# A change to a kernel

A Trainium2 kernel in Tile for eight cores. Each change is traced through the code before it is run; then its result is given, and at the end why.

## The inputs

From the reference program:

~~~python
D_MODEL = 2048
BATCH = 1
SEQ = 256
DEPTH = 2
HEAD_DIM = 128
HA = 8
GA = 2
RA = HA // GA
HB = 8
WIN = 128
BLK = 128
GRID_W = 64
NA_KH = 8
NA_KW = 16
ROT_DIM = HEAD_DIM // 4
ROPE_THETA = 500000.0
D_FF = 5632
CONV_W = 3
EPS = 1e-6
NEG_INF = -1e30
QA_W = HA * HEAD_DIM
KA_W = GA * HEAD_DIM
QB_W = HB * HEAD_DIM
IN_SIZES = (QA_W, KA_W, KA_W, QB_W, QB_W, QB_W, D_MODEL, D_MODEL)
IN_COLS = QA_W + 2 * KA_W + 3 * QB_W + 2 * D_MODEL
kernel_name = "hybrid_window_gqa_neighbourhood_convffn_adaln"
_drawn_inputs = setup_float32
def setup_float32(seed: int = 0) -> dict:
    key = jax.random.key(0)
    ks = jax.random.split(key, 22)
    def nrm(k, shape, scale):
        return jax.random.normal(k, shape, jnp.float32) * scale
    L, D = DEPTH, D_MODEL
    return {
        "x": nrm(ks[0], (BATCH, SEQ, D), 1.0),
        "c": nrm(ks[1], (BATCH, D), 1.0),
        "ada_w": nrm(ks[2], (L, D, 6 * D), 0.5 * D ** -0.5),
        "ada_b": nrm(ks[3], (L, 6 * D), 0.02),
        "norm_mix": 1.0 + nrm(ks[4], (L, D), 0.05),
        "norm_ffn": 1.0 + nrm(ks[5], (L, D), 0.05),
        "w_in": nrm(ks[6], (L, D, IN_COLS), D ** -0.5),
        "qn_a": 1.0 + nrm(ks[7], (L, HEAD_DIM), 0.05),
        "kn_a": 1.0 + nrm(ks[8], (L, HEAD_DIM), 0.05),
        "qn_b": 1.0 + nrm(ks[9], (L, HEAD_DIM), 0.05),
        "kn_b": 1.0 + nrm(ks[10], (L, HEAD_DIM), 0.05),
        "sink_a": nrm(ks[11], (L, HA), 1.0),
        "rel_bias_b": nrm(ks[12], (L, HB, 2 * NA_KH - 1, 2 * NA_KW - 1), 0.5),
        "w_proj_a": nrm(ks[13], (L, QA_W, D), QA_W ** -0.5),
        "w_proj_b": nrm(ks[14], (L, QB_W, D), QB_W ** -0.5),
        "w_out": nrm(ks[15], (L, D, D), D ** -0.5),
        "w_up": nrm(ks[16], (L, D, 2 * D_FF), D ** -0.5),
        "conv_w": nrm(ks[17], (L, CONV_W, 2 * D_FF), CONV_W ** -0.5),
        "conv_b": nrm(ks[18], (L, 2 * D_FF), 0.02),
        "w_down": nrm(ks[19], (L, D_FF, D), D_FF ** -0.5),
    }
def setup_float32(seed=0):
    import zlib
    import numpy as np
    out = dict(_drawn_inputs(seed))
    spreads = {}
    factors = {'norm_mix': 8.0,
     'qn_a': 8.0,
     'kn_a': 8.0,
     'qn_b': 8.0,
     'kn_b': 8.0,
     'sink_a': 8.0,
     'conv_b': 7.016}
    for name, (base, spread) in spreads.items():
        noise = np.random.default_rng([zlib.crc32(name.encode()), seed]).standard_normal(out[name].shape)
        drawn = base * np.exp(spread * noise) if base else spread * noise
        out[name] = __import__('jax').numpy.asarray(drawn.astype(out[name].dtype))
    for name, factor in factors.items():
        out[name] = (out[name] * factor).astype(out[name].dtype)
    return out
def setup_inputs():
    return {k: jnp.asarray(v).astype(jnp.bfloat16) for k, v in setup_float32(0).items()}
~~~

## The kernel

This version passes the check below. Parts that the changes do not touch are left out, as marked.

~~~python
from collections import deque
from contextlib import ExitStack
import ml_dtypes
import numpy as np
import concourse.bass as bass
import concourse.tile as tile
from concourse import mybir
A = mybir.AluOpType
AF = mybir.ActivationFunctionType
F32 = mybir.dt.float32
F32R = mybir.dt.float32r
F16 = mybir.dt.float16
U16 = mybir.dt.uint16
BF = mybir.dt.bfloat16
X = mybir.AxisListType.X
ENG = mybir.EngineType
ALL = [list(range(8))]
EPS = 1e-6
NEG = -1e30
FF = 5632
FC = 704
HALF = ((0, 128), (128, 128))
def input_shard_spec():
    c8 = ("core_a", "core_b", "hbm")
    return {
        "norm_mix": (None, c8),
        "norm_ffn": (None, c8),
        "w_proj_a": (None, None, c8),
        "w_proj_b": (None, None, c8),
        "w_out": (None, None, c8),
        "w_down": (None, c8, None),
    }
# ... lines 33 to 55 left out
    flag = np.zeros((2, 128, 2))
# ... lines 57 to 62 left out
def kernel(tc, ins, outs):
# ... lines 64 to 72 left out
    V = nc.vector
    with tc.sbuf_pool(name="const", bufs=1) as cp, tc.sbuf_pool(name="wts", bufs=1) as wp, \
            tc.sbuf_pool(name="work", bufs=1) as sp, tc.psum_pool(name="ps", bufs=1) as pp, \
            tc.tile_pool(name="dr", bufs=1, space=bass.MemoryType.DRAM) as dp, \
            tc.manual_schedule():
        def bank(tag="a", bufs=5):
            return pp.tile([128, 512], F32, name="pt_" + tag, tag=tag, bufs=bufs)
        def small():
            return bank("s", 2)
        def work(shape, dt, tag, bufs=2):
            return sp.tile(list(shape), dt, name=tag, tag=tag, bufs=bufs)
        def const(shape, dt, name):
            return cp.tile(list(shape), dt, name=name)
        dmas = []
        depth = [8]
        def load(dst, src):
            d = nc.sync.dma_start(out=dst, in_=src)
            if len(dmas) >= depth[0]:
                tc.add_manual_dep(d.ins, dmas[-depth[0]].ins.name,
                                  mybir.DependencyInfo(mybir.DependencyClass.Sync, mybir.DependencyReason.DATA),
                                  reason="queue depth")
            dmas.append(d)
        def ring(shape):
            return wp.tile(list(shape), BF, name="ring", tag="ring", bufs=12)
        fillers = deque()
        def fill(n):
            while n > 0 and fillers:
                try:
                    next(fillers[0])
                    n -= 1
                except StopIteration:
                    fillers.popleft()
        def drain(g):
            while g in fillers:
                fill(1)
        def filler(g):
            fillers.append(g)
            return g
# ... lines 111 to 117 left out
        flag = const([128, 2], F32, "flag")
        maskt = work([128, 512], BF, "PT", 2)
        snk = const([1, 4], BF, "snk")
        tabpad = work([15, 4, 128], BF, "P", 2)
        tabd = dp.tile([15, 4, 128], BF, name="tabd")
        xb = work([128, 2, 256], BF, "P", 2)
        def ada_tile():
            return wp.tile([128, 8, 256], BF, name="ada", tag="ada", bufs=4)
        D = nc.scalar.dma_start
        D(out=rc16[:], in_=ins["c"][0].rearrange("(k p) -> k p", p=128))
        D(out=cb[:], in_=nc.inline_tensor(b_np, name="tab_b")[:, :])
# ... lines 129 to 135 left out
        def ada_load(l, parts):
            for part in parts:
                for h in range(2):
                    w = ada_tile()
                    for q in range(2):
                        k0 = 8 * h + 4 * q
                        load(w[:, 4 * q:4 * q + 4, :],
                             ins["ada_w"][l][128 * k0:128 * k0 + 512, bass.ds(pid * 256 + part * 2048, 256)].rearrange(
                                 "(k p) c -> p k c", p=128))
                    adaw[l, part, h] = w
        ada_load(0, (1, 0))
        D(out=cf[:], in_=nc.inline_tensor(f_np, name="tab_f")[:, :])
# ... lines 148 to 150 left out
        D(out=r256[12:14, :], in_=ins["norm_mix"][:, :])
        D(out=r256[14:16, :], in_=ins["norm_ffn"][:, :])
# ... lines 153 to 168 left out
        ps = small()
# ... lines 170 to 185 left out
        def small_loads():
            for i, n in enumerate(("qn_a", "kn_a", "qn_b", "kn_b")):
                D(out=r128[2 * i:2 * i + 2, :], in_=ins[n][:, :])
            D(out=flag[:], in_=nc.inline_tensor(flag_np, name="tab_flag")[bass.ds(apid // 4, 1)].rearrange("o p f -> (o p) f"))
            D(out=xb[:], in_=ins["x"][0, :, bass.ds(apid * 256, 256)].rearrange("(t p) c -> p t c", p=128))
            for l in range(2):
                D(out=tabpad[:, 2 * l:2 * l + 2, 48:79],
                  in_=ins["rel_bias_b"][l, bass.ds((apid % 4) * 2, 2)].rearrange("h r c -> r h c"))
            D(out=snk[:].rearrange("o (l h) -> o l h", l=2),
              in_=ins["sink_a"][:, bass.ds((apid % 4) * 2, 2)].unsqueeze(0))
            D(out=trig[:].rearrange("p a t -> p (a t)"),
              in_=nc.inline_tensor(trig_np, name="tab_trig")[bass.ds(apid // 4, 1)].rearrange("o p f -> (o p) f"))
            D(out=maskt[:], in_=nc.inline_tensor(mask_np, name="tab_mask")[bass.ds(apid // 4, 1)].rearrange("o p f -> (o p) f"))
            for l in range(2):
                D(out=r704[3 * l:3 * l + 3],
                  in_=ins["conv_w"][l].rearrange("t (h c) -> t h c", h=2)[:, :, bass.ds(apid * FC, FC)])
            D(out=r704[6:8], in_=ins["conv_b"][:, :].rearrange("l (h c) -> l h c", h=2)[:, :, bass.ds(apid * FC, FC)])
        def bias_loads():
            nc.gpsimd.dma_start(out=tabd[:], in_=tabpad[:])
            for i in range(4):
                for rt in range(4):
                    src = bass.AP(tabd.tensor, tabd[:].offset + (4 + rt) * 512 + 128 * i, [[1, 64], [512, 4], [1, 64]])
                    D(out=brev[64 * (rt % 2):64 * (rt % 2) + 64, i, rt // 2, :].rearrange("p (i c) -> p i c", i=4), in_=src)
        small_loads()
        def bcast(ps, off, col, blocks):
            o = off
            for b, m in enumerate(blocks):
                if m == 1:
                    mm(ps[:, o:o + 1], ones[0:1, :], col[0:1, b:b + 1], start=True, stop=True)
                else:
                    dg = work([128, 128], F32, "diag")
                    V.tensor_scalar(dg[0:m, 0:m], ident[0:m, 0:m], col[0:m, b:b + 1], None, A.mult)
                    mm(ps[:, o:o + m], ones[0:m, :], dg[0:m, 0:m], start=True, stop=True)
                o += m
        pre = work([128, 256], F32, "pre")
        xT = work([128, 2, 256], F32, "xT")
        g1all = const([128, 8, 4], F32, "g1all")
        def modcol(l):
            if l not in mods:
                mods[l] = work([128, 6, 2], F32, "mod")
            return mods[l]
        def ada_gen(l, *parts):
            mod = modcol(l)
            s = bank("ada", 1)
            n = 0
            for z, part in enumerate(parts):
# ... lines 232 to 245 left out
        def gfac(l, part, base):
            g = work([128, 2], F32, "gfac")
            V.tensor_scalar(g[:], modcol(l)[:, part, :], 1.0, None, A.add)
            V.tensor_tensor(g[:], g[:], p256[:, :, base + l], A.mult)
            return g
        class Exchange:
            count = 0
            def __init__(self, dsts):
                self.es = ExitStack()
                self.dsts = dsts
                self.cc = self.es.enter_context(tc.collective(
                    replica_groups=ALL, shared_outs=[d[:] for d in dsts], sems=len(dsts),
                    stream=("even", "odd")[Exchange.count % 2]))
                Exchange.count += 1
                self.left = len(dsts)
            def send(self, i, src, pattern="R p f -> S p R f", how="repeat"):
                d = self.dsts[i]
                inc = self.cc.remote_dma_broadcast_einops(d[:], src, remote_sem=self.cc.sems[i], **{how: pattern})
                self.cc.wait_inc(self.cc.sems[i], inc, acquire=[d[:]])
                self.left -= 1
                if not self.left:
                    self.es.close()
                return d
# ... lines 269 to 273 left out
        ps = small()
# ... lines 275 to 302 left out
        brev = work([128, 4, 2, 256], BF, "ag", 5)
        koff = [((ppid + 6) // 8) * ((ppid * -1 + 11) // 8), (ppid + 6) // 8]
        def load_kc(dst, src, nk):
            for h in range(0, nk, 4):
                load(dst[:, h:h + 4, :], src[128 * h:128 * h + 512].rearrange("(k p) c -> p k c", p=128))
        def load_layer(l):
            w = {}
            f, r4 = pid // 4, pid % 4
            W = ins["w_in"][l]
            offs = dict(q=pid * 256 + f * 512, k=f * 1536 + f * r4 * 256 + 1024, v=f * 2304 + f * r4 * 256 + 1280,
                        ga=pid * 256 + 4608, gb=pid * 256 + 6656)
            def win(n):
                w[n] = ring([128, 16, 256])
                load_kc(w[n], W[:, bass.ds(offs[n], 256)], 16)
# ... lines 317 to 359 left out
            w["dn"] = dn
            return w
        def norm_dsts():
            return [work([128, 8, 258], F16, "ag", 5), work([128, 8, 256], F16, "ag", 5), work([8, 256], F32, "rows", 2)]
        class Norm:
            def __init__(self, x, g, sh, xc, first):
                self.x, self.g, self.sh, self.xc, self.first = x, g, sh, xc, first
                self.sq, self.msgs = [], []
            def make(self, t):
                msg = work([128, 2, 129 - t], F16, "msg", 2)
                for j in range(2):
                    V.scalar_tensor_tensor(msg[:, j, 1 - t:129 - t], self.x[:, j, 128 * t:128 * t + 128], self.g[:, j:j + 1],
                                           pre[:, 128 * t:128 * t + 128], A.mult, A.mult)
                    if t == 0:
                        V.tensor_copy(msg[:, j, 0:1], self.sh[:, j:j + 1])
                sq = work([128, 2, 128], F32R, "w1", 6)
                act(sq[:], self.x[:, :, 128 * t:128 * t + 128], AF.Square)
                self.sq.append(sq)
                self.msgs.append(msg)
            def send(self, t):
                self.xc.send(self.first + t, self.msgs[t][:].rearrange("p j t -> p (j t)"))
            def row(self):
                s = small()
                for t in range(2):
                    for j in range(2):
                        mm(s[0:1, 128 * t:128 * t + 128], onesr[:, 0:1], self.sq[t][:, j, :], start=t == 0 and j == 0,
                           stop=t == 1 and j == 1)
                row = work([1, 256], F32, "row", 1)
                V.scalar_tensor_tensor(row[:], s[0:1, 0:256], 256 * EPS, pre2[:], A.add, A.mult)
                self.xc.send(self.first + 2, row[:], "R p f -> S (R p) f")
        def recv_post(rows):
            s = small()
            mm(s[:, 0:256], ones[0:8, :], rows[:], start=True, stop=True)
            post = work([128, 256], F32, "post", 2)
            act(post[:], s[:, 0:256], AF.Ln, scale=1.0 / 2048)
            act(post[:], post[:], AF.Exp, scale=-0.5)
            return post
        def next_pre(post):
            npre, npre2 = work([128, 256], F32, "pre"), work([1, 256], F32, "pre2")
            V.tensor_tensor(npre[:], post[:], pre[:], A.mult)
            V.tensor_scalar(npre[:], npre[:], 1.0, None, A.min)
            V.tensor_tensor(npre2[:], npre[0:1, :], npre[0:1, :], A.mult)
            return npre, npre2
        def half_mm(ps, wt, c0, R, t, k):
            if t == 0:
                mm(ps[:, 0:129], wt[:, k, c0:c0 + 128], R[0][:, k // 2, 129 * (k % 2):129 * (k % 2) + 129], start=k == 0, stop=False)
            else:
                mm(ps[:, 129:257], wt[:, k, c0:c0 + 128], R[1][:, k // 2, 128 * (k % 2):128 * (k % 2) + 128], start=False,
                   stop=k == 15)
        def rec(ps, post, dst):
            V.tensor_tensor(dst, ps[:, 1:257], post[:], A.mult)
            c = work([128, 1], F32, "ccol", 8)
            V.tensor_copy(c[:], ps[:, 0:1])
            return c
        post = None
        R = None
        for l in range(2):
            if l == 0:
                w = load_layer(0)
            if l == 0:
                H = work([128, 16, 256], F16, "H", 2)
                HL = work([128, 16, 256], F16, "H", 2)
            def proj(wt, j, ps):
                for k in range(16):
                    if l == 0:
                        mm(ps[:, 1:257], wt[:, k, 128 * j:128 * j + 128], H[:, k, :], start=k == 0, stop=k == 15)
                    else:
                        for t in range(2):
                            half_mm(ps, wt, 128 * j, R, t, k)
                    yield
            v = work([128, 2, 256], F16, "v", 1)
            G = [work([128, 2, 256], F16, "gate%d" % j, 1) for j in range(2)]
            def v_gen():
                vT = work([128, 2, 256], F16, "P", 2)
                for i in range(2):
                    ps = bank()
                    yield from proj(w["v"], i, ps)
                    if l:
                        y = work([128, 256], F32, "w1", 6)
                        c = rec(ps, post, y[:])
                        act(vT[:, i, :], y[:], AF.Identity, bias=c[:])
                    else:
                        V.tensor_copy(vT[:, i, :], ps[:, 1:257])
                    yield
                yield
                ps = bank()
                for kt in range(2):
                    for i in range(2):
                        mm(ps[:, 256 * kt + 128 * i:256 * kt + 128 * i + 128], vT[:, i, 128 * kt:128 * kt + 128], ident16[:],
                           start=True, stop=True)
                V.tensor_copy(v[:].rearrange("p t c -> p (t c)"), ps[:])
                yield
            def gate_gen(j, b):
                ps = bank()
                yield from proj(w[("ga", "gb")[b]], j, ps)
                e = work([128, 256], F32, "w1", 6)
                if l:
                    V.tensor_tensor(e[:], ps[:, 1:257], post[:], A.mult)
                    c = work([128, 1], F32, "ccol", 8)
                    V.tensor_scalar(c[:], ps[:, 0:1], -1.0, None, A.mult)
                    act(e[:], e[:], AF.Exp, scale=-1.0, bias=c[:])
                else:
                    act(e[:], ps[:, 1:257], AF.Exp, scale=-1.0)
                act(e[:], e[:], AF.Ln, bias=1.0)
                act(G[j][:, b, :], e[:], AF.Exp, scale=-1.0)
                yield
            class Chain:
                def __init__(self, c, bks):
                    self.c, self.bks = c, bks
                def start(self):
                    g = qkg[:, self.c:self.c + 1]
                    self.sq = work([128, 512], F32R, "w2", 4)
                    self.qg = work([128, 512], F32, "qn", 2)
                    if l == 0:
                        act(self.sq[:], self.bks[0][:], AF.Square)
                        act(self.qg[:], self.bks[0][:], AF.Identity, scale=g)
                    else:
                        qf = work([128, 512], F32, "w2", 4)
                        cs_ = []
                        for i in range(2):
                            cs_.append(rec(self.bks[i], post, qf[:, 256 * i:256 * i + 256]))
                        cg = []
                        for i in range(2):
                            x_ = work([128, 1], F32, "ccol", 8)
                            V.tensor_tensor(x_[:], cs_[i][:], g, A.mult)
                            cg.append(x_)
                        for i in range(2):
                            z = slice(256 * i, 256 * i + 256)
                            act(self.sq[:, z], qf[:, z], AF.Square, bias=cs_[i][:])
                        for i in range(2):
                            z = slice(256 * i, 256 * i + 256)
                            act(self.qg[:, z], qf[:, z], AF.Identity, scale=g, bias=cg[i][:])
                def mid(self):
                    self.ss, self.s3 = small(), small()
                    mm(self.ss[:], onesr[:], self.sq[:], start=True, stop=True)
                    mm(self.s3[0:32, :], rot, self.qg[0:32, :], start=True, stop=True)
                def fin(self):
                    rr = work([128, 512], F32, "w2", 4)
                    act(rr[:], self.ss[:], AF.Ln, bias=epsc[:], scale=1.0 / 128)
                    act(rr[:], rr[:], AF.Exp, scale=-0.5)
                    qg = self.qg
                    q3 = qg[0:32].rearrange("p (h t) -> p h t", h=2)
                    t = work([32, 2, 256], F32, "w2", 4)
                    bc = lambda a: a.unsqueeze(1).broadcast_to([32, 2, 256])
                    V.tensor_tensor(q3, q3, bc(trig[:, 0, :]), A.mult)
                    V.tensor_tensor(t[:], self.s3[0:32].rearrange("p (h t) -> p h t", h=2), bc(trig[:, 1, :]), A.mult)
                    V.tensor_tensor(q3, q3, t[:], A.add)
                    qh = work([128, 512], F16, "qh", 2)
                    ql = None
                    if l == 0:
                        ql = work([128, 512], F16, "ql", 2)
                        V.tensor_tensor(qg[:], qg[:], rr[:], A.mult)
                        act(qh[:], qg[:], AF.Copy)
                        V.tensor_tensor(ql[:], qg[:], qh[:], A.subtract)
                    else:
                        V.tensor_tensor(qh[:], qg[:], rr[:], A.mult)
                    return qh, ql
            fill_order = [v_gen()] + ([ada_gen(0, 3)] if l == 0 else []) + [gate_gen(j, b) for b in range(2) for j in range(2)] + \
                [ada_gen(l, 4)]
            vg, gg = fill_order[0], fill_order[-5:-1]
            if l == 0:
                Kb, Qb = bank(), bank()
                def qk_mm(bk, wt, k):
                    for i in range(2):
                        for s_, src in enumerate((H, HL)):
                            mm(bk[:, 256 * i:256 * i + 256], wt[:, k, 128 * i:128 * i + 128], src[:, k, :],
                               start=k == 0 and i == 0 and s_ == 0, stop=k == 15 and i == 1 and s_ == 1)
                for k in range(16):
                    h32 = work([128, 256], F32, "w1", 6)
                    act(h32[:], xn[k // 4][:, k % 4, :], AF.Identity, bias=g1all[:, k // 2, 2 + k % 2:3 + k % 2],
                        scale=g1all[:, k // 2, k % 2:k % 2 + 1])
                    V.tensor_copy(H[:, k, :], h32[:])
                    V.tensor_tensor(HL[:, k, :], h32[:], H[:, k, :], A.subtract)
                    qk_mm(Kb, w["k"], k)
                bias_loads()
                ps = small()
                mm(ps[:, 0:8], r128[:], identb[0:8, 0:8], start=True, stop=True)
                mm(ps[:, 8:12], onesb[0:1, :], snk[:], start=True, stop=True)
                pc = const([128, 12], F32, "pc")
                V.tensor_copy(pc[:], ps[:, 0:12])
                qkg = const([128, 4], F32, "qkg")
                V.tensor_scalar(qkg[:], pc[:, 0:4], flag[:, 0:1], None, A.mult)
                V.scalar_tensor_tensor(qkg[:], pc[:, 4:8], flag[:, 1:2], qkg[:], A.mult, A.add)
                V.tensor_scalar(qkg[:, 0:2], qkg[:, 0:2], float(128 ** -0.5), None, A.mult)
                chk, chq = Chain(2, [Kb]), Chain(0, [Qb])
                chk.start()
# ... lines 546 to 553 left out
                    filler(g)
                kh, kl = chk.fin()
                chq.start()
                fill(8)
                chq.mid()
                snkc = const([128, 4], F32, "snkc")
                nflag = const([128, 1], F32, "nflag")
                cw = const([128, 11, 8], F32, "cw")
                qh, ql = chq.fin()
                V.tensor_scalar(nflag[:], flag[:, 1:2], NEG, None, A.mult)
                V.tensor_scalar(snkc[:], pc[:, 8:12], flag[:, 0:1], nflag[:], A.mult, A.add)
                bmask = const([128, 4, 2, 256], BF, "bmask")
                for i in range(4):
                    V.scalar_tensor_tensor(bmask[:, i].rearrange("p t k -> p (t k)"), brev[:, i].rearrange("p t k -> p (t k)"),
                                           flag[:, 1:2], maskt[:], A.mult, A.add)
                drain(vg)
                ps = small()
                for i in range(4):
# ... lines 572 to 575 left out
                mm(ps[:, 80:88], r704[:, 1, 576:704], identb[0:8, 0:8], start=True, stop=True)
                mm(ps[:, 88:96], r704[:, 1, 448:576], identb[0:8, 0:8], start=True, stop=True)
                mm(ps[0:64, 72:80], r704[:, 0, 640:704], identb[0:8, 0:8], start=True, stop=True)
                cwf = cw[:].rearrange("p a b -> p (a b)")
                psx = bank()
                for j in range(2):
                    for t in range(2):
                        mm(psx[:, 256 * j + 128 * t:256 * j + 128 * t + 128], xb[:, t, 128 * j:128 * j + 128], identb,
                           start=True, stop=True)
                act(xT[:].rearrange("p j t -> p (j t)"), psx[:], AF.Copy)
                V.tensor_copy(cwf[:, 0:72], ps[:, 0:72])
                V.tensor_copy(cwf[:, 80:88], ps[:, 80:88])
                V.tensor_copy(cwf[0:64, 72:80], ps[0:64, 72:80])
                V.tensor_copy(cwf[64:128, 72:80], ps[64:128, 88:96])
            else:
                bks = [bank() for _ in range(4)]
                for t in range(2):
                    for i in range(4):
                        for k in range(16):
                            half_mm(bks[i], w["kq"[i // 2]], 128 * (i % 2), R, t, k)
                        if t == 1 and i == 1:
                            post = recv_post(R[2])
                            chk, chq = Chain(3, bks[0:2]), Chain(1, bks[2:4])
                            chk.start()
                chk.mid()
                for g in fill_order:
                    filler(g)
                chq.start()
                fill(10)
                kh, kl = chk.fin()
                chq.mid()
                fill(8)
                qh, ql = chq.fin()
                pre, pre2 = next_pre(post)
                drain(vg)
                fill(6)
            prods = [(qh, kh)] if l else [(qh, kh), (qh, kl), (ql, kh)]
            def scores(t):
                S = bank()
                for i in range(2):
                    dst = S[:, 256 * i:256 * i + 256]
                    mm(dst, revb, bmask[:, 2 * l + i, 1 - t, :], start=True, stop=False)
                    for z, (a_, b_) in enumerate(prods):
                        mm(dst, a_[:, 256 * i + 128 * t:256 * i + 128 * t + 128], b_[:, bass.ds(koff[i] * 256, 256)],
                           start=False, stop=z == len(prods) - 1)
                m = work([128, 2], F32, "mx")
                V.tensor_reduce(m[:], S[:].rearrange("p (t k) -> p t k", t=2), X, A.max)
                V.tensor_tensor(m[:], m[:], snkc[:, 2 * l:2 * l + 2], A.max)
                nm = work([128, 2], F32, "nm")
                V.tensor_scalar(nm[:], m[:], -1.0, None, A.mult)
                es = work([128, 2], F32, "es")
                V.tensor_tensor(es[:], snkc[:, 2 * l:2 * l + 2], m[:], A.subtract)
                sm = work([128, 2], F32, "sm")
                P = work([128, 512], F16, "P")
                for i in range(2):
                    act(P[:, 256 * i:256 * i + 256], S[:, 256 * i:256 * i + 256], AF.Exp, bias=nm[:, i:i + 1],
                        accum_out=sm[:, i:i + 1])
                act(es[:], es[:], AF.Exp)
                V.tensor_tensor(sm[:], sm[:], es[:], A.add)
                V.reciprocal(sm[:], sm[:])
                for i in range(2):
                    V.tensor_scalar(P[:, 256 * i:256 * i + 256], P[:, 256 * i:256 * i + 256], sm[:, i:i + 1], None, A.mult)
                return P
            def transp(P):
                ps = bank()
                for i in range(2):
                    for kt in range(2):
                        c = 256 * i + 128 * kt
                        mm(ps[:, c:c + 128], P[:, c:c + 128], ident16[:], start=True, stop=True)
                PT = work([128, 512], F16, "PT", 2)
                V.tensor_copy(PT[:], ps[:])
                return PT
            xo = Exchange([work([128, 8, 256], F16, "ag", 5) for _ in range(2)])
            def attend(PT, t):
                ps = bank()
                for i in range(2):
                    for kt in range(2):
                        mm(ps[:, 128 * i:128 * i + 128], v[:, kt, bass.ds(koff[i] * 128, 128)],
                           PT[:, 256 * i + 128 * kt:256 * i + 128 * kt + 128], start=kt == 0, stop=kt == 1)
                o = work([128, 256], F16, "snd", 2)
                V.tensor_copy(o[:], ps[:, 0:256])
                return xo.send(t, o[:])
            P0 = scores(0)
            fill(4)
            P1 = scores(1)
            fill(14)
            T0 = transp(P0)
            fill(6)
            O = [attend(T0, 0)]
            T1 = transp(P1)
            fill(6)
            O.append(attend(T1, 1))
            for g in gg:
                drain(g)
            M = []
            xm = Exchange([work([128, 8, 256], F16, "ag", 5) for _ in range(2)])
            for t in range(2):
                m = work([128, 2, 128], F16, "snd", 2)
                for j in range(2):
                    ps = bank()
                    for b in range(2):
                        for q in range(8):
                            mm(ps[:, 128 * b:128 * b + 128], w["pr"][:, 8 * b + q, 128 * j:128 * j + 128],
                               O[t][:, 4 * b + q // 2, 128 * (q % 2):128 * (q % 2) + 128], start=q == 0, stop=q == 7)
                    y = work([128, 2, 128], F32, "w1", 6)
                    V.tensor_tensor(y[:], ps[:, 0:256].rearrange("p (b t) -> p b t", b=2), G[j][:, :, 128 * t:128 * t + 128],
                                    A.mult)
                    V.tensor_tensor(m[:, j, :], y[:, 0, :], y[:, 1, :], A.add)
                M.append(xm.send(t, m[:].rearrange("p j t -> p (j t)")))
            fill(1000)
            g2 = gfac(l, 4, 14)
            x1 = work([128, 2, 256], F32, "xT")
            RF = norm_dsts()
            xh = Exchange(RF)
            nm_ = Norm(x1, g2, modcol(l)[:, 3, :], xh, 0)
            for t, (t0, n) in enumerate(HALF):
                ps = bank()
                for k in range(16):
                    for j in range(2):
# ... lines 695 to 697 left out
                for j in range(2):
                    V.scalar_tensor_tensor(x1[:, j, t0:t0 + n], ps[:, 128 * j:128 * j + 128], modcol(l)[:, 2, j:j + 1],
                                           xT[:, j, t0:t0 + n], A.mult, A.add)
                nm_.make(t)
                nm_.send(t)
            filler(ada_gen(l, 5))
            fill(1000)
            nm_.row()
            aT = work([128, 6, 256], BF, "aT", 1)
            def unit(ps):
                y = work([128, 256], F32, "w1", 6)
                return y, rec(ps, post, y[:])
            def shift(u):
                act(u[0][:], u[0][:], AF.Identity, bias=u[1][:])
            def conv1(u, ch, d):
                act(d, u[0][:], AF.Identity, bias=cw[:, ch, 6 + l:7 + l], scale=cw[:, ch, 3 * l + 1:3 * l + 2])
            def conv2(u, ch, d):
                V.scalar_tensor_tensor(d[:, 1:256], u[0][:, 0:255], cw[:, ch, 3 * l:3 * l + 1], d[:, 1:256], A.mult, A.add)
                V.scalar_tensor_tensor(d[:, 0:255], u[0][:, 1:256], cw[:, ch, 3 * l + 2:3 * l + 3], d[:, 0:255], A.mult, A.add)
            def silu(src, m):
                sg = work([128, 256], F32, "w1", 6)
                act(sg[0:m], src, AF.Exp, scale=-1.0)
                act(sg[0:m], sg[0:m], AF.Ln, bias=1.0)
                act(sg[0:m], sg[0:m], AF.Exp, scale=-1.0)
                return sg
            def gated(us, i):
                cv = work([128, 2, 256], F32, "w2", 4)
                for h in range(2):
                    shift(us[h])
                    conv1(us[h], 2 * i + h, cv[:, h, :])
                for h in range(2):
                    conv2(us[h], 2 * i + h, cv[:, h, :])
                sg = silu(cv[:, 0, :], 128)
                V.tensor_tensor(cv[:, 1, :], cv[:, 0, :], cv[:, 1, :], A.mult)
                V.tensor_tensor(aT[:, i, :], sg[:], cv[:, 1, :], A.mult)
            def up_mm(ps, wt, c0, t):
                for k in range(16):
                    half_mm(ps, wt, c0, RF, t, k)
            bks = [bank() for _ in range(4)]
            for t in range(2):
                for i, ps in enumerate(bks):
                    up_mm(ps, w["up"][i % 2], 128 * (i // 2), t)
            post = recv_post(RF[2])
            us = [unit(ps) for ps in bks]
            for i in range(2):
                gated(us[2 * i:2 * i + 2], i)
            for i in range(2):
                us = []
                for h in range(2):
                    ps = bank()
                    for t in range(2):
                        up_mm(ps, w["up"][2 + h], 128 * i, t)
                    us.append(unit(ps))
                gated(us, 2 + i)
            class Pair:
                def __getitem__(self, ix):
                    return w["up"][4 + ix[1] // 8][ix[0], ix[1] % 8, ix[2]]
            def last(q):
                ps = bank()
                for t in range(2):
                    up_mm(ps, Pair(), 128 * q, t)
                u = unit(ps)
                d = work([128, 2, 256], F32, "w2", 4)
                shift(u)
                conv1(u, 8 + q, d[:, 0, :])
                conv2(u, 8 + q, d[:, 0, :])
                return d
            da = last(0)
            sa = silu(da[:, 0, :], 128)
            db = last(1)
            sb = silu(db[0:64, 0, :], 64)
            V.tensor_tensor(sa[:], sa[:], da[:, 0, :], A.mult)
            vt = work([128, 256], F32, "w1", 6)
            V.tensor_copy(vt[0:64], db[64:128, 0, :])
            V.tensor_tensor(sb[0:64], sb[0:64], db[0:64, 0, :], A.mult)
            dc = last(2)
            V.tensor_copy(vt[64:128], dc[0:64, 0, :])
            V.tensor_copy(dc[0:64, 1, :], dc[64:128, 0, :])
            V.tensor_tensor(aT[:, 4, :], sa[:], vt[:], A.mult)
            V.tensor_tensor(aT[0:64, 5, :], sb[0:64], dc[0:64, 1, :], A.mult)
            pre, pre2 = next_pre(post)
            x2 = work([128, 2, 256], F32, "xT")
            E = [work([128, 8, 256], BF, "ag", 5) for _ in range(2)]
            if l == 0:
                nxt = norm_dsts()
            else:
                nxt = [work([128, 8, 256], BF, "ag", 5) for _ in range(2)]
            xe = Exchange(E + nxt)
            Dall = work([128, 2, 8, 256], BF, "H", 2)
            def down(t):
                def part(ps, r, ks):
                    for k in ks:
                        m = 128 if k < 5 else 64
                        for j in range(2):
                            mm(ps[:, 128 * j:128 * j + 128], w["dn"][k][0:m, 256 * r + 128 * j:256 * r + 128 * j + 128],
                               aT[0:m, k, 128 * t:128 * t + 128], start=k == 0 and j == 0, stop=k == 5 and j == 1)
                    if ks[-1] == 5:
                        if r % 2:
                            act(Dall[:, t, r, :], ps[:, 0:256], AF.Copy)
                        else:
                            V.tensor_copy(Dall[:, t, r, :], ps[:, 0:256])
# ... lines 799 to 855 left out
~~~

## The check

Each version is built for the chip and then run in the instruction-level simulator with its race detector on. The run must end, and the outputs must be finite and agree with the reference within bounds. A version can fail by a data race, a semaphore race, a deadlock, NaN or inf, wrong values, a read of memory that it has not written, or a refusal by the build. The simulator fills memory that was never written with NaN and refuses most reads of bytes that still belong to an earlier tile. Tile gives a tile its slot at its first write; tiles of one tag take their slots in the order in which the code first writes them, while other ready work may be reordered; a deadlock over slots is found when the kernel is built.

## Change 1, to the kernel above

~~~diff
--- before.py
+++ after.py
@@ -205,7 +205,7 @@
             for i in range(4):
                 for rt in range(4):
                     src = bass.AP(tabd.tensor, tabd[:].offset + (4 + rt) * 512 + 128 * i, [[1, 64], [512, 4], [1, 64]])
-                    D(out=brev[64 * (rt % 2):64 * (rt % 2) + 64, i, rt // 2, :].rearrange("p (i c) -> p i c", i=4), in_=src)
+                    nc.gpsimd.dma_start(out=brev[64 * (rt % 2):64 * (rt % 2) + 64, i, rt // 2, :].rearrange("p (i c) -> p i c", i=4), in_=src)
         small_loads()
         def bcast(ps, off, col, blocks):
             o = off
@@ -372,7 +372,7 @@
                                            pre[:, 128 * t:128 * t + 128], A.mult, A.mult)
                     if t == 0:
                         V.tensor_copy(msg[:, j, 0:1], self.sh[:, j:j + 1])
-                sq = work([128, 2, 128], F32R, "w1", 6)
+                sq = work([128, 2, 128], F32R, "w1", 4)
                 act(sq[:], self.x[:, :, 128 * t:128 * t + 128], AF.Square)
                 self.sq.append(sq)
                 self.msgs.append(msg)
@@ -429,30 +429,29 @@
                     yield
             v = work([128, 2, 256], F16, "v", 1)
             G = [work([128, 2, 256], F16, "gate%d" % j, 1) for j in range(2)]
+            vT = work([128, 2, 256], F16, "P", 2)
             def v_gen():
-                vT = work([128, 2, 256], F16, "P", 2)
                 for i in range(2):
                     ps = bank()
                     yield from proj(w["v"], i, ps)
                     if l:
-                        y = work([128, 256], F32, "w1", 6)
+                        y = work([128, 256], F32, "w1", 4)
                         c = rec(ps, post, y[:])
                         act(vT[:, i, :], y[:], AF.Identity, bias=c[:])
                     else:
                         V.tensor_copy(vT[:, i, :], ps[:, 1:257])
                     yield
-                yield
+            def v_turn():
                 ps = bank()
                 for kt in range(2):
                     for i in range(2):
                         mm(ps[:, 256 * kt + 128 * i:256 * kt + 128 * i + 128], vT[:, i, 128 * kt:128 * kt + 128], ident16[:],
                            start=True, stop=True)
-                V.tensor_copy(v[:].rearrange("p t c -> p (t c)"), ps[:])
-                yield
+                act(v[:].rearrange("p t c -> p (t c)"), ps[:], AF.Copy)
             def gate_gen(j, b):
                 ps = bank()
                 yield from proj(w[("ga", "gb")[b]], j, ps)
-                e = work([128, 256], F32, "w1", 6)
+                e = work([128, 256], F32, "w1", 4)
                 if l:
                     V.tensor_tensor(e[:], ps[:, 1:257], post[:], A.mult)
                     c = work([128, 1], F32, "ccol", 8)
@@ -468,13 +467,13 @@
                     self.c, self.bks = c, bks
                 def start(self):
                     g = qkg[:, self.c:self.c + 1]
-                    self.sq = work([128, 512], F32R, "w2", 4)
+                    self.sq = work([128, 512], F32R, "w2", 3)
                     self.qg = work([128, 512], F32, "qn", 2)
                     if l == 0:
                         act(self.sq[:], self.bks[0][:], AF.Square)
                         act(self.qg[:], self.bks[0][:], AF.Identity, scale=g)
                     else:
-                        qf = work([128, 512], F32, "w2", 4)
+                        qf = work([128, 512], F32, "w2", 3)
                         cs_ = []
                         for i in range(2):
                             cs_.append(rec(self.bks[i], post, qf[:, 256 * i:256 * i + 256]))
@@ -494,12 +493,12 @@
                     mm(self.ss[:], onesr[:], self.sq[:], start=True, stop=True)
                     mm(self.s3[0:32, :], rot, self.qg[0:32, :], start=True, stop=True)
                 def fin(self):
-                    rr = work([128, 512], F32, "w2", 4)
+                    rr = work([128, 512], F32, "w2", 3)
                     act(rr[:], self.ss[:], AF.Ln, bias=epsc[:], scale=1.0 / 128)
                     act(rr[:], rr[:], AF.Exp, scale=-0.5)
                     qg = self.qg
                     q3 = qg[0:32].rearrange("p (h t) -> p h t", h=2)
-                    t = work([32, 2, 256], F32, "w2", 4)
+                    t = work([32, 2, 256], F32, "w2", 3)
                     bc = lambda a: a.unsqueeze(1).broadcast_to([32, 2, 256])
                     V.tensor_tensor(q3, q3, bc(trig[:, 0, :]), A.mult)
                     V.tensor_tensor(t[:], self.s3[0:32].rearrange("p (h t) -> p h t", h=2), bc(trig[:, 1, :]), A.mult)
@@ -525,7 +524,7 @@
                             mm(bk[:, 256 * i:256 * i + 256], wt[:, k, 128 * i:128 * i + 128], src[:, k, :],
                                start=k == 0 and i == 0 and s_ == 0, stop=k == 15 and i == 1 and s_ == 1)
                 for k in range(16):
-                    h32 = work([128, 256], F32, "w1", 6)
+                    h32 = work([128, 256], F32, "w1", 4)
                     act(h32[:], xn[k // 4][:, k % 4, :], AF.Identity, bias=g1all[:, k // 2, 2 + k % 2:3 + k % 2],
                         scale=g1all[:, k // 2, k % 2:k % 2 + 1])
                     V.tensor_copy(H[:, k, :], h32[:])
@@ -554,18 +553,23 @@
                     filler(g)
                 kh, kl = chk.fin()
                 chq.start()
+                bmask = const([128, 4, 2, 256], BF, "bmask")
+                for i in range(4):
+                    nc.gpsimd.tensor_scalar(bmask[:, i].rearrange("p t k -> p (t k)"), brev[:, i].rearrange("p t k -> p (t k)"),
+                                            flag[:, 1:2], None, A.mult)
+                    nc.gpsimd.tensor_tensor(bmask[:, i].rearrange("p t k -> p (t k)"), bmask[:, i].rearrange("p t k -> p (t k)"),
+                                            maskt[:], A.add)
                 fill(8)
                 chq.mid()
+                fill(9)
                 snkc = const([128, 4], F32, "snkc")
                 nflag = const([128, 1], F32, "nflag")
-                cw = const([128, 11, 8], F32, "cw")
+                cw = const([128, 11, 10], F32, "cw")
                 qh, ql = chq.fin()
                 V.tensor_scalar(nflag[:], flag[:, 1:2], NEG, None, A.mult)
                 V.tensor_scalar(snkc[:], pc[:, 8:12], flag[:, 0:1], nflag[:], A.mult, A.add)
-                bmask = const([128, 4, 2, 256], BF, "bmask")
-                for i in range(4):
-                    V.scalar_tensor_tensor(bmask[:, i].rearrange("p t k -> p (t k)"), brev[:, i].rearrange("p t k -> p (t k)"),
-                                           flag[:, 1:2], maskt[:], A.mult, A.add)
+                fill(9)
+                drain(vg)
                 drain(vg)
                 ps = small()
                 for i in range(4):
@@ -576,17 +580,21 @@
                 mm(ps[:, 80:88], r704[:, 1, 576:704], identb[0:8, 0:8], start=True, stop=True)
                 mm(ps[:, 88:96], r704[:, 1, 448:576], identb[0:8, 0:8], start=True, stop=True)
                 mm(ps[0:64, 72:80], r704[:, 0, 640:704], identb[0:8, 0:8], start=True, stop=True)
-                cwf = cw[:].rearrange("p a b -> p (a b)")
                 psx = bank()
                 for j in range(2):
                     for t in range(2):
                         mm(psx[:, 256 * j + 128 * t:256 * j + 128 * t + 128], xb[:, t, 128 * j:128 * j + 128], identb,
                            start=True, stop=True)
                 act(xT[:].rearrange("p j t -> p (j t)"), psx[:], AF.Copy)
-                V.tensor_copy(cwf[:, 0:72], ps[:, 0:72])
-                V.tensor_copy(cwf[:, 80:88], ps[:, 80:88])
-                V.tensor_copy(cwf[0:64, 72:80], ps[0:64, 72:80])
-                V.tensor_copy(cwf[64:128, 72:80], ps[64:128, 88:96])
+                psv = ps[:, 0:96].rearrange("p (a b) -> p a b", b=8)
+                V.tensor_copy(cw[:, 0:9, 0:8], psv[:, 0:9, :])
+                V.tensor_copy(cw[:, 10, 0:8], psv[:, 10, :])
+                V.tensor_copy(cw[0:64, 9, 0:8], psv[0:64, 9, :])
+                V.tensor_copy(cw[64:128, 9, 0:8], psv[64:128, 11, :])
+                for z in range(2):
+                    wsum = cw[:, :, 8 + z]
+                    V.tensor_tensor(wsum, cw[:, :, 3 * z], cw[:, :, 3 * z + 1], A.add)
+                    V.tensor_tensor(wsum, wsum, cw[:, :, 3 * z + 2], A.add)
             else:
                 bks = [bank() for _ in range(4)]
                 for t in range(2):
@@ -606,9 +614,9 @@
                 chq.mid()
                 fill(8)
                 qh, ql = chq.fin()
+                drain(vg)
+                fill(9)
                 pre, pre2 = next_pre(post)
-                drain(vg)
-                fill(6)
             prods = [(qh, kh)] if l else [(qh, kh), (qh, kl), (ql, kh)]
             def scores(t):
                 S = bank()
@@ -658,7 +666,8 @@
             P0 = scores(0)
             fill(4)
             P1 = scores(1)
-            fill(14)
+            fill(18)
+            v_turn()
             T0 = transp(P0)
             fill(6)
             O = [attend(T0, 0)]
@@ -677,7 +686,7 @@
                         for q in range(8):
                             mm(ps[:, 128 * b:128 * b + 128], w["pr"][:, 8 * b + q, 128 * j:128 * j + 128],
                                O[t][:, 4 * b + q // 2, 128 * (q % 2):128 * (q % 2) + 128], start=q == 0, stop=q == 7)
-                    y = work([128, 2, 128], F32, "w1", 6)
+                    y = work([128, 2, 128], F32, "w1", 4)
                     V.tensor_tensor(y[:], ps[:, 0:256].rearrange("p (b t) -> p b t", b=2), G[j][:, :, 128 * t:128 * t + 128],
                                     A.mult)
                     V.tensor_tensor(m[:, j, :], y[:, 0, :], y[:, 1, :], A.add)
@@ -704,32 +713,29 @@
             fill(1000)
             nm_.row()
             aT = work([128, 6, 256], BF, "aT", 1)
-            def unit(ps):
-                y = work([128, 256], F32, "w1", 6)
-                return y, rec(ps, post, y[:])
-            def shift(u):
-                act(u[0][:], u[0][:], AF.Identity, bias=u[1][:])
-            def conv1(u, ch, d):
-                act(d, u[0][:], AF.Identity, bias=cw[:, ch, 6 + l:7 + l], scale=cw[:, ch, 3 * l + 1:3 * l + 2])
-            def conv2(u, ch, d):
-                V.scalar_tensor_tensor(d[:, 1:256], u[0][:, 0:255], cw[:, ch, 3 * l:3 * l + 1], d[:, 1:256], A.mult, A.add)
-                V.scalar_tensor_tensor(d[:, 0:255], u[0][:, 1:256], cw[:, ch, 3 * l + 2:3 * l + 3], d[:, 0:255], A.mult, A.add)
+            def unit(ps, ch):
+                u = work([128, 258], F32, "u", 4)
+                V.tensor_tensor(u[:, 1:257], ps[:, 1:257], post[:], A.mult)
+                V.tensor_scalar(u[:, 0:258:257], ps[:, 0:1].broadcast_to([128, 2]), -1.0, None, A.mult)
+                b = work([128, 1], F32, "ccol", 8)
+                V.scalar_tensor_tensor(b[:], ps[:, 0:1], cw[:, ch, 8 + l:9 + l], cw[:, ch, 6 + l:7 + l], A.mult, A.add)
+                d = work([128, 256], F32, "d", 5)
+                act(d[:], u[:, 1:257], AF.Identity, bias=b[:], scale=cw[:, ch, 3 * l + 1:3 * l + 2])
+                return u, ch, d
+            def taps(x_):
+                u, ch, d = x_
+                V.scalar_tensor_tensor(d[:], u[:, 0:256], cw[:, ch, 3 * l:3 * l + 1], d[:], A.mult, A.add)
+                V.scalar_tensor_tensor(d[:], u[:, 2:258], cw[:, ch, 3 * l + 2:3 * l + 3], d[:], A.mult, A.add)
+                return d
             def silu(src, m):
-                sg = work([128, 256], F32, "w1", 6)
+                sg = work([128, 256], F32, "w1", 4)
                 act(sg[0:m], src, AF.Exp, scale=-1.0)
                 act(sg[0:m], sg[0:m], AF.Ln, bias=1.0)
                 act(sg[0:m], sg[0:m], AF.Exp, scale=-1.0)
                 return sg
-            def gated(us, i):
-                cv = work([128, 2, 256], F32, "w2", 4)
-                for h in range(2):
-                    shift(us[h])
-                    conv1(us[h], 2 * i + h, cv[:, h, :])
-                for h in range(2):
-                    conv2(us[h], 2 * i + h, cv[:, h, :])
-                sg = silu(cv[:, 0, :], 128)
-                V.tensor_tensor(cv[:, 1, :], cv[:, 0, :], cv[:, 1, :], A.mult)
-                V.tensor_tensor(aT[:, i, :], sg[:], cv[:, 1, :], A.mult)
+            def gate(sg, dg, dv, i):
+                V.tensor_tensor(dg[:], dg[:], dv[:], A.mult)
+                V.tensor_tensor(aT[:, i, :], sg[:], dg[:], A.mult)
             def up_mm(ps, wt, c0, t):
                 for k in range(16):
                     half_mm(ps, wt, c0, RF, t, k)
@@ -738,43 +744,49 @@
                 for i, ps in enumerate(bks):
                     up_mm(ps, w["up"][i % 2], 128 * (i // 2), t)
             post = recv_post(RF[2])
-            us = [unit(ps) for ps in bks]
-            for i in range(2):
-                gated(us[2 * i:2 * i + 2], i)
-            for i in range(2):
-                us = []
-                for h in range(2):
-                    ps = bank()
-                    for t in range(2):
-                        up_mm(ps, w["up"][2 + h], 128 * i, t)
-                    us.append(unit(ps))
-                gated(us, 2 + i)
+            us = [unit(ps, i) for i, ps in enumerate(bks)]
             class Pair:
                 def __getitem__(self, ix):
                     return w["up"][4 + ix[1] // 8][ix[0], ix[1] % 8, ix[2]]
-            def last(q):
+            def tile_mm(q):
                 ps = bank()
+                wt, c0 = (w["up"][2 + q % 2], 128 * (q // 2)) if q < 4 else (Pair(), 128 * (q - 4))
                 for t in range(2):
-                    up_mm(ps, Pair(), 128 * q, t)
-                u = unit(ps)
-                d = work([128, 2, 256], F32, "w2", 4)
-                shift(u)
-                conv1(u, 8 + q, d[:, 0, :])
-                conv2(u, 8 + q, d[:, 0, :])
-                return d
-            da = last(0)
-            sa = silu(da[:, 0, :], 128)
-            db = last(1)
-            sb = silu(db[0:64, 0, :], 64)
-            V.tensor_tensor(sa[:], sa[:], da[:, 0, :], A.mult)
-            vt = work([128, 256], F32, "w1", 6)
-            V.tensor_copy(vt[0:64], db[64:128, 0, :])
-            V.tensor_tensor(sb[0:64], sb[0:64], db[0:64, 0, :], A.mult)
-            dc = last(2)
-            V.tensor_copy(vt[64:128], dc[0:64, 0, :])
-            V.tensor_copy(dc[0:64, 1, :], dc[64:128, 0, :])
+                    up_mm(ps, wt, c0, t)
+                return unit(ps, 4 + q)
+            def pair(us, i):
+                dg = taps(us[0])
+                sg = silu(dg[:], 128)
+                dv = taps(us[1])
+                return lambda: gate(sg, dg, dv, i)
+            us += [tile_mm(0)]
+            done = pair(us[0:2], 0)
+            us += [tile_mm(1)]
+            nxt_ = pair(us[2:4], 1)
+            done()
+            us += [tile_mm(2)]
+            nxt_()
+            done = pair(us[4:6], 2)
+            us += [tile_mm(3)]
+            done()
+            us += [tile_mm(4)]
+            done = pair(us[6:8], 3)
+            us += [tile_mm(5)]
+            da = taps(us[8])
+            sa = silu(da[:], 128)
+            done()
+            us += [tile_mm(6)]
+            db = taps(us[9])
+            sb = silu(db[0:64, :], 64)
+            V.tensor_tensor(sa[:], sa[:], da[:], A.mult)
+            vt = work([128, 256], F32, "w1", 4)
+            V.tensor_copy(vt[0:64], db[64:128, :])
+            dc = taps(us[10])
+            V.tensor_tensor(sb[0:64], sb[0:64], db[0:64, :], A.mult)
+            V.tensor_copy(vt[64:128], dc[0:64, :])
+            V.tensor_copy(db[0:64, :], dc[64:128, :])
             V.tensor_tensor(aT[:, 4, :], sa[:], vt[:], A.mult)
-            V.tensor_tensor(aT[0:64, 5, :], sb[0:64], dc[0:64, 1, :], A.mult)
+            V.tensor_tensor(aT[0:64, 5, :], sb[0:64], db[0:64, :], A.mult)
             pre, pre2 = next_pre(post)
             x2 = work([128, 2, 256], F32, "xT")
             E = [work([128, 8, 256], BF, "ag", 5) for _ in range(2)]
~~~

### Trace

1. The diff, hunk by hunk.
 - `bias_loads`: the 16 `brev` loads move from the scalar queue to gpsimd.
 - Tag `w1` goes from 6 to 4, `w2` from 4 to 3.
 - `vT` (tag `P`) is created outside `v_gen`; its transposes become `v_turn`, whose copy is on ScalarE.
 - `bmask` moves up, as a gpsimd `tensor_scalar` plus a `tensor_tensor`.
 - `cw` grows to `[128, 11, 10]`, with tap sums in columns 8 and 9.
 - Fill counts change; in layer 1 `drain(vg)` precedes `next_pre`.
 - `v_turn()` is called after `P1 = scores(1)`.
 - The convolution is rewritten with tags `u` (4) and `d` (5); `unit`, `taps`, `pair` and `tile_mm` replace `gated` and `last`.

2. `brev`. `tabd` is written by a gpsimd DMA and now read by gpsimd DMAs. Does sharing a queue drop the wait? The Trainium skill's DMA page says that two DMAs on one queue are not ordered and that only the completion semaphore orders them. Tile tracks `tabd` as written then read, and DMA completions have their own clocks, apart from the engine's. The access pattern and tensor are unchanged, so the dependency is found as before. The i and rt loops fill partitions 0–63 and 64–127 of both `rt // 2` planes for all four i: 16 loads, no hole.

3. `bmask` on GpSimd. The operands `brev`, `flag`, `maskt` and `bmask` are all SBUF; the PSUM skill page's ban on GpSimd does not apply. `flag[:, 1:2]` is an fp32 pointer scalar. The flag appears to select a branch (`qkg` uses both columns that way), and a product with 0 or 1 survives bf16 exactly; the second operation adds the same mask. Each GpSimd core reads its own partitions, and Tile orders the pair. `bias_loads()` precedes it, and `scores`, the reader, follows. This closes.

4. `w1` with 4 slots. Peaks: `h32` one at a time; `Norm.make` holds two `sq` until `row()`; two `sg` coexist between `pair(us[2:4], 1)` and `done()`; at the end `sa`, `sb`, `vt` are three. All fit.

5. `w2` with 3 slots, layer 1, in order of first write: `qf_k`, `sq_k`, `qf_q`, `sq_q`. The fourth needs `qf_k`, whose last readers are the chk activations, earlier in code. `rr_k` needs `sq_k`, read by `chk.mid()`, earlier. `t_k` needs `qf_q`, read in `chq.start()`, earlier. `rr_q` needs `sq_q`, read in `chq.mid()`, before `chq.fin()`. Layer 0 has `sq_k`, `rr_k`, `t_k`, `sq_q`, `rr_q`, `t_q`; `sq_q` needs `sq_k`, whose `mid` reader has to precede `chk.fin()`, though that call is left out. No cycle here.

6. Tag `P`, 2 slots, layer 0: `tabpad`, `xb`, `vT`, `P0`, `P1`. `vT` takes the slot `tabpad` leaves, `P0` the one `xb` leaves after `psx`. `P1`'s Exp on ScalarE needs `vT` free, and `v_turn` reads it later in code. Is that circular? The transposes run on TensorE and need only `vT`, already drained, and a bank; nothing in them needs `P1`. Banks in layer 1: S of `P1`, two gate banks at most around `fill(18)`, and one for `v_turn`: four of five. TensorE reaches the transposes while ScalarE waits. `T0` and `attend` come after `v_turn()`, so `v` is written before its first read.

7. `drain(vg)` occurs twice in layer 0; the second finds `g in fillers` false and does nothing. In layer 1 the drain runs before `next_pre`, and `v_gen` uses `post`, which `next_pre` only reads.

8. `cw`. `psv` views columns 0–95 as 12 blocks of 8: block 9 is 72:80, block 10 is 80:88, block 11 is 88:96, matching the old copies. Blocks 0–8 and 10 are copied in full; block 9 gets 0:64 from block 9 and 64:128 from block 11. So columns 0–7 are written for all 11 blocks before the sums read 3z, 3z+1 and 3z+2, which end at 5. The `wsum` columns are written before use.

9. Convolution arithmetic. With c = `ps[:, 0:1]` and v = ps·post, the old code convolved v + c with zero padding. Now the bias is c·(w0+w1+w2)+b, and `0:258:257` selects columns 0 and 257, set to −c. At t = 0 the left tap adds −c·w0, cancelling that share; at t = 255 the same holds with w2. `u[:, 0:256]` is t−1 and `u[:, 2:258]` is t+1. Columns 0, 1..256 and 257 are all written. Each VectorE operation has at most one PSUM tensor input.

10. Channel map. `unit(ps, i)` gives 0–3 for the first four. `tile_mm(q)` gives weights `up[2 + q % 2]` at `128 * (q // 2)` and channel 4+q, equal to the old 4+2i+h; q = 4..6 gives `Pair` and channels 8..10. In the tail, `db[0:64, :]` is overwritten with `dc[64:128, :]` only after `sb` has multiplied by the old content, and `vt` took the upper half earlier.

11. Tag `d`, 5 slots. d0–d3, then d4 in `tile_mm(0)`. d5 needs d0, last read by `done()`, which follows `tile_mm(1)` in code. d5 is written on ScalarE; the gate is on VectorE and needs `sg` of pair 0, whose activations precede d5. VectorE gets there through taps of d2 and d3, already written. d6 needs d1 (same gate), d7 d2, d8 d3, d9 d4, d10 d5: all released earlier in code.

12. Tag `u`, 4 slots. u0–u3 fill it. `us += [tile_mm(0)]` writes u4 on VectorE, needing u0, but `taps(us[0])`, also on VectorE, is later in code. Does that block? If VectorE kept strictly to code order, yes. By the stated rule first writes within one tag keep code order, while other ready work may move unless `tc.manual_schedule()` fixes its order. `taps(us[0])` writes no new tile: it updates d0 in place and reads u0 and `cw`, all ready, so but for `tc.manual_schedule()` it might go ahead of u4. u5 needs u1, read in pair 0, earlier; u6 needs u2, u7 u3, u8 u4, u9 u5, u10 u6, each read earlier. The cycle closes only by reordering, and `tc.manual_schedule()` leaves doubt of that.

13. Space: `u` about 4.1 KiB and `d` 5 KiB per partition are added, 4 KiB leaves `w1` and `w2`. The total cannot be formed from printed lines.

14. Weighing. Values and coverage close; the ordering does but for the doubt in step 12. The riskiest access is the write of u4 before `taps(us[0])`; should the order be strict, the build would report a deadlock. The forecast is that the version passes.

Verdict before the run: it passes the check (chance of passing: 66 in 100).

### Result

The version was refused by the build.

~~~text
ValueError: Not enough space for pool "work" with 90.03125 kb per partition, max_allocated=0 in MemoryType.SB. There was 84.96875 kb per partition left
Pool allocated at kernel.py:85
~~~

## Trying a fix

The message says pool "work" asks for 90.03125 KiB per partition where 84.96875 KiB is left: 5.0625 KiB too much. The change adds `u`, four 1032-byte tiles padded to 1056, and `d`, five 1 KiB tiles: 9.125 KiB. The cuts of `w1` and `w2` return 4 KiB. A repair can overlay tags whose lives do not meet. `qh`, `ql` and `vT` end before the convolution and match `d` in size: kh, kl, qh, ql and vT fill five slots. `u` fits `w2` with four slots. This keeps the rewrite and its counts, unlike cutting `u` or `d`. The same slot slip shows in code order: u4 precedes u0's taps, d5 precedes `done()`, and P1 precedes vT's last read; the pair order and vT's new tag mend these.

~~~diff
--- before.py
+++ after.py
@@ -430,5 +430,5 @@
             v = work([128, 2, 256], F16, "v", 1)
             G = [work([128, 2, 256], F16, "gate%d" % j, 1) for j in range(2)]
-            vT = work([128, 2, 256], F16, "P", 2)
+            vT = work([128, 2, 256], F16, "d", 5)
             def v_gen():
                 for i in range(2):
@@ -468,5 +468,5 @@
                 def start(self):
                     g = qkg[:, self.c:self.c + 1]
-                    self.sq = work([128, 512], F32R, "w2", 3)
+                    self.sq = work([128, 512], F32R, "w2", 4)
                     self.qg = work([128, 512], F32, "qn", 2)
                     if l == 0:
@@ -474,5 +474,5 @@
                         act(self.qg[:], self.bks[0][:], AF.Identity, scale=g)
                     else:
-                        qf = work([128, 512], F32, "w2", 3)
+                        qf = work([128, 512], F32, "w2", 4)
                         cs_ = []
                         for i in range(2):
@@ -494,18 +494,18 @@
                     mm(self.s3[0:32, :], rot, self.qg[0:32, :], start=True, stop=True)
                 def fin(self):
-                    rr = work([128, 512], F32, "w2", 3)
+                    rr = work([128, 512], F32, "w2", 4)
                     act(rr[:], self.ss[:], AF.Ln, bias=epsc[:], scale=1.0 / 128)
                     act(rr[:], rr[:], AF.Exp, scale=-0.5)
                     qg = self.qg
                     q3 = qg[0:32].rearrange("p (h t) -> p h t", h=2)
-                    t = work([32, 2, 256], F32, "w2", 3)
+                    t = work([32, 2, 256], F32, "w2", 4)
                     bc = lambda a: a.unsqueeze(1).broadcast_to([32, 2, 256])
                     V.tensor_tensor(q3, q3, bc(trig[:, 0, :]), A.mult)
                     V.tensor_tensor(t[:], self.s3[0:32].rearrange("p (h t) -> p h t", h=2), bc(trig[:, 1, :]), A.mult)
                     V.tensor_tensor(q3, q3, t[:], A.add)
-                    qh = work([128, 512], F16, "qh", 2)
+                    qh = work([128, 512], F16, "d", 5)
                     ql = None
                     if l == 0:
-                        ql = work([128, 512], F16, "ql", 2)
+                        ql = work([128, 512], F16, "d", 5)
                         V.tensor_tensor(qg[:], qg[:], rr[:], A.mult)
                         act(qh[:], qg[:], AF.Copy)
@@ -715,5 +715,5 @@
             aT = work([128, 6, 256], BF, "aT", 1)
             def unit(ps, ch):
-                u = work([128, 258], F32, "u", 4)
+                u = work([128, 258], F32, "w2", 4)
                 V.tensor_tensor(u[:, 1:257], ps[:, 1:257], post[:], A.mult)
                 V.tensor_scalar(u[:, 0:258:257], ps[:, 0:1].broadcast_to([128, 2]), -1.0, None, A.mult)
@@ -760,9 +760,9 @@
                 dv = taps(us[1])
                 return lambda: gate(sg, dg, dv, i)
+            done = pair(us[0:2], 0)
             us += [tile_mm(0)]
-            done = pair(us[0:2], 0)
+            done()
             us += [tile_mm(1)]
             nxt_ = pair(us[2:4], 1)
-            done()
             us += [tile_mm(2)]
             nxt_()
~~~

Dropping `qh`, `ql` and `u` returns 8.125 KiB and the fourth `w2` slot costs 2, so the pool falls to about 83.906 KiB, 1.06 below the limit. In layer 0, kh, kl, vT, qh and ql fill all five `d` slots and are read before d0. Each later `u` or `d` then waits only for reads earlier in code. The remaining risk is a fault hidden by the refusal, in the GpSimd mask, the strided `u` write or left-out lines. Chance of passing: 80 in 100.

The patched version passed the check.

The pass confirms that the shortage is gone and that no slot deadlock or race shows in the check; the patched version was not run on a chip. The patch cures the fault, but restores the fourth `w2` slot, takes `vT` out of `P`, puts the first taps ahead of `tile_mm(0)` and puts the first `done()` ahead of `tile_mm(1)`. The three orders called a "slip" are not the fault that the build reported, so the pass does not show that any of them had to change. `qn`, idle in the convolution, is another place to share.

## Why change 1 failed

The message gives the size of the whole pool, and the printed tags of `work` sum to exactly that size: all tags of a pool whose tiles are placed without `offset=` must fit together, since each holds its slots throughout, whether or not its tiles are live at once. A tag costs its slots times its largest tile, padded to 32 bytes. Before the change the printed `work` tags came to 84.90625 KiB, and the smaller `cw` left 96 B more room: 160 B to spare protected the old lines.

On a chip. The build refuses this version, so no program exists and nothing reaches a chip.

The trace in hindsight. Step 13 went wrong: "The total cannot be formed from printed lines." Its own figures, 4.1 + 5 − 4, gave growth of more than 5 KiB, and it stopped there. The total of `work` can be formed: `ag` 20.15625 KiB, `H` 16, `qn` 4, `xT` 4, `aT` 3 and the rest add up to the size that the build reported.

A likely overrun of the limit was also within reach. `ring` takes 12 × 8 KiB and `ada` 4 × 4 KiB, 112 KiB together. The printed const tiles, `bmask` among them, take about 4.8 KiB. `r704`, indexed up to 704 in two halves and loaded without a cast from bf16, takes at least 2.75 KiB; its declaration is left out, and if it has room of its own the sum is about 209.6 KiB against the roughly 208 KiB usable that the Trainium skill's SBUF page gives, with `trig` still uncounted.

Step 8 followed the columns of `cw` but not its growth. Step 12's doubt whether `taps(us[0])` may go ahead of the write of u4 under `tc.manual_schedule()` was not tested: the build stopped at space, and the patched version writes those taps first. Step 14 named the write of u4 as the riskiest point and forecast a pass while the space was still uncounted; the space is what failed.

To carry over. When a change adds pool tags and trims slot counts elsewhere, add up every tag as slots times largest padded tile, and compare the pools with the usable SBUF per partition. A net growth of 5 KiB is reason enough to finish the sum.
